# A change to a kernel

A Trainium2 kernel in raw Bass. Each change is traced through the code before it is run; then its result is given, and at the end why.

## The inputs

From the reference program:

~~~python
D_MODEL = 1024
BATCH = 1
SEQ = 256
DEPTH = 2
GRID_W = 64
HEAD_DIM = 64
ROPE_THETA = 10000.0
PLE_DIM = 256
NORM_EPS = 1e-6
NEG_INF = -1e30
Q_BLOCK = 128
A_HEADS = 4
A_Q_RANK = 256
A_KV_RANK = 128
A_NOPE = 64
A_ROPE = 32
A_V = 64
B_HEADS = 4
B_KV_HEADS = 2
C_PATTERNS = ((128, 1), (512, 4), (2048, 16))
C_HEADS_PER_GROUP = 4
C_BLOCK = 64
D_HEADS = 4
D_KV_HEADS = 2
D_HALF_WINDOW = 128
D_BLOCK = 128
N_BRANCHES = 4
BRANCH_WIDTH = 256
A_COLS = A_Q_RANK + A_KV_RANK + A_ROPE
B_COLS = (B_HEADS + 2 * B_KV_HEADS) * HEAD_DIM
C_COLS = len(C_PATTERNS) * 3 * C_HEADS_PER_GROUP * HEAD_DIM
D_COLS = (D_HEADS + 2 * D_KV_HEADS) * HEAD_DIM
GATE_COLS = N_BRANCHES * D_MODEL
IN_COLS = A_COLS + B_COLS + C_COLS + D_COLS + GATE_COLS
SPLIT_POINTS = (A_COLS, A_COLS + B_COLS, A_COLS + B_COLS + C_COLS, A_COLS + B_COLS + C_COLS + D_COLS)
D_FF = 4096
N_EXPERTS = 8
TOP_K = 2
MOE_FF = 3584
MOE_BLOCK = 128
N_DENSE = (DEPTH + 1) // 2
N_MOE = DEPTH // 2
def setup_inputs(seed: int = 0) -> dict:
    key = jax.random.key(seed)
    ks = iter(jax.random.split(key, 32))
    f32 = jnp.float32
    def w(shape, fan_in):
        return jax.random.normal(next(ks), shape, f32) * (fan_in ** -0.5)
    def gain(shape):
        return 1.0 + 0.05 * jax.random.normal(next(ks), shape, f32)
    return {
        "x": jax.random.normal(next(ks), (BATCH, SEQ, D_MODEL), f32),
        "p": jax.random.normal(next(ks), (DEPTH, BATCH, SEQ, PLE_DIM), f32),
        "w_in": w((DEPTH, D_MODEL, IN_COLS), D_MODEL),
        "a_qa_g": gain((DEPTH, A_Q_RANK)),
        "a_kva_g": gain((DEPTH, A_KV_RANK)),
        "a_w_uq": w((DEPTH, A_Q_RANK, A_HEADS * (A_NOPE + A_ROPE)), A_Q_RANK),
        "a_w_ukv": w((DEPTH, A_KV_RANK, A_HEADS * (A_NOPE + A_V)), A_KV_RANK),
        "b_q_g": gain((DEPTH, HEAD_DIM)),
        "b_k_g": gain((DEPTH, HEAD_DIM)),
        "d_sink": 0.5 * jax.random.normal(next(ks), (DEPTH, D_HEADS), f32),
        "w_branch": w((DEPTH, N_BRANCHES, BRANCH_WIDTH, D_MODEL), BRANCH_WIDTH),
        "w_out": w((DEPTH, D_MODEL, D_MODEL), D_MODEL),
        "mix_pre_g": gain((DEPTH, D_MODEL)),
        "mix_post_g": gain((DEPTH, D_MODEL)),
        "ffn_pre_g": gain((DEPTH, D_MODEL)),
        "ffn_post_g": gain((DEPTH, D_MODEL)),
        "ffn_w_gate": w((N_DENSE, D_MODEL, D_FF), D_MODEL),
        "ffn_w_up": w((N_DENSE, D_MODEL, D_FF), D_MODEL),
        "ffn_w_down": w((N_DENSE, D_FF, D_MODEL), D_FF),
        "router_w": w((N_MOE, D_MODEL, N_EXPERTS), D_MODEL),
        "router_b": 0.01 * jax.random.normal(next(ks), (N_MOE, N_EXPERTS), f32),
        "moe_w_gate": w((N_MOE, N_EXPERTS, D_MODEL, MOE_FF), D_MODEL),
        "moe_w_up": w((N_MOE, N_EXPERTS, D_MODEL, MOE_FF), D_MODEL),
        "moe_w_down": w((N_MOE, N_EXPERTS, MOE_FF, D_MODEL), MOE_FF),
        "ple_w_proj": w((DEPTH, PLE_DIM, D_MODEL), PLE_DIM),
        "ple_w_gate": w((DEPTH, D_MODEL, D_MODEL), D_MODEL),
        "ple_post_g": gain((DEPTH, D_MODEL)),
    }
def setup_inputs(seed=0):
    import zlib
    import numpy as np
    out = dict(_drawn_inputs(seed))
    spreads = {}
    factors = {'d_sink': 3.395, 'router_b': 8.0}
    for name, (base, spread) in spreads.items():
        noise = np.random.default_rng([zlib.crc32(name.encode()), seed]).standard_normal(out[name].shape)
        drawn = base * np.exp(spread * noise) if base else spread * noise
        out[name] = __import__('jax').numpy.asarray(drawn.astype(out[name].dtype))
    for name, factor in factors.items():
        out[name] = (out[name] * factor).astype(out[name].dtype)
    return out
~~~

## The kernel

This version passes the check below. Parts that the changes do not touch are left out, as marked.

~~~python
from contextlib import ExitStack
import numpy as np
import concourse.bass as bass
from concourse import mybir
ALU = mybir.AluOpType
ACT = mybir.ActivationFunctionType
AX = mybir.AxisListType
F32 = mybir.dt.float32
F32R = mybir.dt.float32r
I32 = mybir.dt.int32
P = 128
D_MODEL, SEQ, DEPTH = 1024, 256, 2
NT = SEQ // P
# ... lines 14 to 26 left out
D_FF, MOE_FF, N_EXPERTS = 4096, 3584, 8
CAP = P
# ... lines 29 to 44 left out
def constants():
    c = np.zeros((P, CONST_W), np.float32)
# ... lines 47 to 52 left out
    put("iota", np.broadcast_to(p.astype(np.float32), (P, P)))
    put("iota8", np.broadcast_to(np.tile(np.arange(8, dtype=np.float32), NT), (P, NT * 8)))
# ... lines 55 to 73 left out
BRANCH_ID = {"A": 0, "B": 1, "C": 2, "D": 3}
WIDE_Z = [(B0, 512), (A0, B0 - A0), (D0, 512), (C0, 512)]
NARROW_Z = [(c, 256) for c in range(C0 + 512, D0, 256)]
def mixer_steps():
    zn = [("z", s) for s in NARROW_Z]
    steps = [("z", s) for s in WIDE_Z] + [("norm_b",), ("rope", "Bq"), ("rope", "Bk"), zn[0]]
    steps += [("swap", "Bq"), ("swap", "Bk"), ("norm_a",), zn[1], ("swap", "An")]
    fillers = {("B", 0): [zn[2], ("project_a",), zn[3]], ("B", 1): zn[4:5], ("B", 2): zn[5:6], ("B", 3): zn[6:7]}
    staged = {("B", 1): "Aq", ("B", 2): "Ak", ("B", 3): "C0q", ("A", 0): "Dq", ("A", 1): "Dk", ("A", 2): "C0k",
# ... lines 83 to 86 left out
    for j, (b, h) in enumerate(heads):
# ... lines 88 to 90 left out
        if b == "B":
            steps += fillers[(b, h)]
        else:
            steps += [("fill", fill)]
            if (b, h) == ("C", 0):
                steps += [("more", j, b, h)]
            steps += [("fill", fill + 1)]
            fill += 2
        steps += [("turn", j, b, h)]
        last_of_branch = h == 3
        if not last_of_branch:
            steps += [("score", j + 1) + heads[j + 1]]
        steps += [("pv", j, b, h)]
        if b == "C" and not last_of_branch:
            steps += [("more", j + 1) + heads[j + 1]]
        if item:
            steps += [("swap", item)]
        if last_of_branch and j + 1 < len(heads):
            steps += [("score", j + 1) + heads[j + 1]]
    steps += [("fill", u) for u in range(fill, 32)]
    return steps
MIXER = mixer_steps()
NSETS = {"A": 1, "B": 1, "C": 2, "D": 1}
JOBS = [(s[2], s[3]) for s in MIXER if s[0] == "score"]
SET0 = [sum(NSETS[b] for b, _ in JOBS[:j]) for j in range(len(JOBS) + 1)]
SETS = SET0[-1]
# ... lines 117 to 122 stand in the diff
    for layer in range(DEPTH):
        order += [(layer, kind, t) for kind in ("low_q", "low_kv") for t in range(NT)]
        order += [(layer, kind, t) for t in range(NT) for kind in ("post", "fpre")]
        order += [(layer, "fpost", t) for t in range(NT)]
        for t in range(NT):
            order += [(layer, "ple", t)] + ([(layer + 1, "pre", t)] if layer + 1 < DEPTH else [])
    return {k: n for n, k in enumerate(order)}
STAT = statistics()
def exchange_uses():
    uses = []
    def add(layer, *name):
        uses.append((layer,) + name)
    for layer in range(DEPTH):
        for s in MIXER:
            if s[0] == "z":
                for t in range(NT if s[1] in WIDE_Z else 1):
                    add(layer, "z", s[1][0], t)
            elif s[0] == "swap":
                for i in range(2 if s[1] in ("Aq", "Ak", "An") else 1):
                    add(layer, "swap", s[1], i)
            elif s[0] == "project_a":
                for t in range(NT):
                    add(layer, "qa", t)
                    add(layer, "kva", t)
            elif s[0] == "turn":
                for g in range(NSETS[s[2]]):
# ... lines 149 to 165 left out
def z_block(column):
    return [c for c, w in WIDE_Z + NARROW_Z if c <= column < c + w][0]
# ... lines 168 to 193 left out
class ExpertPass:
    def __init__(self, sem, tag, slots, loads0):
        self.slots, self.loads0 = slots, loads0
        self.first_row = 0 if tag == "moe" else N_EXPERTS
# ... lines 198 to 208 left out
def for_chunks(engine, chunk):
# ... lines 210 to 217 left out
    with engine.Fori(1, N_EXPERTS) as e:
        expert(e)
def ring_plan():
    plan, at, loops = {}, 0, {}
    for layer in range(DEPTH):
        for s in MIXER:
# ... lines 224 to 227 left out
            if s[0] == "fill" and s[1] % 8 == 0:
# ... lines 229 to 232 left out
                plan[at] = (layer, "branch", b)
# ... lines 234 to 238 left out
        at += (D_FF if layer % 2 == 0 else N_EXPERTS * MOE_FF) // CW * 3
# ... lines 240 to 253 left out
ALL_CHUNKS = N_EXPERTS * E_CHUNKS
def trunk(nc, args):
# ... lines 256 to 260 left out
    with ctx:
# ... lines 262 to 290 left out
        rtr_b = sb("rtr_b", [P, NT, 8])
        sumsq = sb("sumsq", [P, len(STAT)])
        var = sb("var", [P, len(STAT)])
        rstd = sb("rstd", [P, len(STAT)])
        sumsq_b = sb("sumsq_b", [P, NT, 6])
        var_b = sb("var_b", [P, NT, 6])
        rstd_b = sb("rstd_b", [P, NT, 6])
        minus_half = sb("minus_half", [P, NT * 6])
        peak = sb("peak", [P, 2, NT, 2])
        top = sb("top", [P, 2, NT])
        bias = sb("bias", [P, 2, NT])
        total = sb("total", [P, 2, NT])
        sunk = sb("sunk", [P, 2, NT])
        inv = sb("inv", [P, 2, NT])
        egate = sb("egate", [P, 2, SEQ])
        def carve(start=0):
            at = [start]
            def take(n):
                at[0] += n
                assert at[0] <= WORK
                return work[:, at[0] - n:at[0]]
            return take
        take = carve()
        z = take(NT * GATE0).rearrange("p (t c) -> p t c", t=NT)
        qaT = take(4 * SEQ).rearrange("p (b s) -> p b s", b=4)
        kaT = take(4 * SEQ).rearrange("p (b s) -> p b s", b=4)
# ... lines 317 to 323 stand in the diff
        oT = oT.rearrange("p (b s) -> p b s", b=NK)
        qcT = take(6 * SEQ).rearrange("p (b s) -> p b s", b=6)
        kT = take(2 * SEQ).rearrange("p (b s) -> p b s", b=2)
        kcT = take(8 * SEQ).rearrange("p (b s) -> p b s", b=8)
        NPT = 3
        pT = take(NPT * 2 * SEQ).rearrange("p (n k s) -> p n k s", n=NPT, k=NT)
        kva = take(NT * 512).rearrange("p (t c) -> p t c", t=NT)
        staged = take(2 * NT * 384).rearrange("p (n t c) -> p n t c", n=2, t=NT)
        rot = take(2 * 384).rearrange("p (n c) -> p n c", n=2)
        qa_sb = xn[:, :, 0:384]
        mergedT = xn[:, :, :].rearrange("p t (b s) -> p (t b) s", s=SEQ)
        zT_hi = nc.alloc_sbuf_tensor_at("zT_hi", [P, NK, SEQ], F32R, offset=hT_at)
        zT_lo = rounded("zT_lo", 13376, [P, NK, SEQ])
        z_hi_w = rounded("z_hi_w", 15424, [P, 2, SLOT])
        on_qa, on_heads, on_kc = [rounded(f"narrow_hi{at}", at, [P, NK, CW]) for at in (7488, 16448, 19520)]
        NARROW_HI = [on_qa, on_kc, on_heads, on_kc, on_heads, on_kc, on_heads]
        gate_hi_low = rounded("gate_hi_low", 12096, [P, NT, 4, P])[:, :, :, :]
        gate_hi_b = rounded("gate_hi_b", 0, [P, NT, GATE0])[:, :, B0:C0].rearrange("p t (k c) -> p t k c", k=4)
        up_gate_hi_w = rounded("up_gate_hi_w", 0, [P, 4, SLOT])
        halved = work[:, 0:2048].rearrange("p (t d) -> p t d", t=NT)
        ple_tmp = work[:, 2048:4096].rearrange("p (t d) -> p t d", t=NT)
        weight_hi_w = rounded("weight_hi_w", 5120, [P, 4, SLOT])
        junk = work[:, 4096:4096 + D_MODEL]
        down_hi_w = rounded("down_hi_w", 8192, [P, 2, SLOT])
        down_lo_w = rounded("down_lo_w", 12288, [P, 2, SLOT])
        hidden_hi = rounded("hidden_hi", 16384, [P, 4, SEQ])
        hidden_lo = rounded("hidden_lo", 17408, [P, 4, SEQ])
        take = carve(18432)
        hidden = take(2 * SEQ)
        silu = take(4 * SEQ)
# ... lines 354 to 359 left out
        tokens_hi = rounded("tokens_hi", 20992, [P, NK, CAP])
        tokens_lo = rounded("tokens_lo", 22016, [P, NK, CAP])
        y_sb, token_rows = work[:, 23040:24064], work[:, 24064:25088]
        back_sb = work[:, 13312:17408].rearrange("p (t n d) -> p t n d", t=NT, n=2)
        take = carve(25088)
        p_sb = take(NT * PLE_DIM).rearrange("p (t c) -> p t c", t=NT)
        pleT = take(2 * SEQ).rearrange("p (k s) -> p k s", k=2)
# ... lines 367 to 370 left out
        take = carve(small_at)
        lg = take(NT * 8).rearrange("p (t e) -> p t e", t=NT)
        eq = take(NT * 8).rearrange("p (t e) -> p t e", t=NT)
        idx = take(NT * 8).rearrange("p (t e) -> p t e", t=NT)
        first = take(NT * 8).rearrange("p (t e) -> p t e", t=NT)
        second = take(NT * 8).rearrange("p (t e) -> p t e", t=NT)
        chosen = take(NT * 8).rearrange("p (t e) -> p t e", t=NT)
        rank = take(3 * 8).rearrange("p (t e) -> p t e", t=3)
        row_f = take(2 * NT).rearrange("p (n t) -> p n t", n=2)
        rt = take(NT * 8).rearrange("p (n t) -> p n t", t=NT)
        overflow_f = take(8)
        pick = take(NT * CAP).rearrange("p (t n) -> p t n", t=NT)
        overflow = sb("overflow", [P, 1], I32)
        row_at = sb("row_at", [P, 2, NT], I32)
        slot_rows = nc.dram_tensor("expert_slot_rows", ((2 * N_EXPERTS + 1) * CAP, D_MODEL), F32, kind="Internal").ap()
        by_expert = slot_rows.rearrange("(e s) d -> e s d", s=CAP)
# ... lines 387 to 414 left out
        unit_ready, egate_done, unit_done = sem("unit_ready"), sem("gate_exp_ready"), sem("unit_merged")
# ... lines 416 to 422 left out
        proj_in, rows_zero, rows_zeroed = sem("proj_weights_loaded"), sem("zero_row_ready"), sem("token_rows_zeroed")
# ... lines 424 to 428 left out
        weight_hi, weight_split = sem("weight_hi_ready"), sem("weight_split")
# ... lines 430 to 446 left out
        def stream_slot(layer, n):
            if n < len(NARROW_Z):
                return WHERE[(layer, "z") + NARROW_Z[n] + (0,)], slice(0, CW)
            order, c = divmod(n - len(NARROW_Z), 8)
# ... lines 451 to 461 left out
        def released(pos):
# ... lines 463 to 466 left out
            if kind == "gate":
                order = BRANCH_ORDER.index("ABCD"[what[2]])
                return unit_ready, UNITS * layer + 8 * order + 2 * what[3] + 2
            if kind == "branch":
                return unit_ready, UNITS * layer + 8 * BRANCH_ORDER.index("ABCD"[what[2]]) + 8
# ... lines 472 to 478 left out
        def _(sp):
            w_in_v = [w_in[l].rearrange("(k p) c -> p k c", p=P) for l in range(DEPTH)]
            def load(pos):
# ... lines 482 to 495 left out
                else:
                    dst = dst.rearrange("p (k c) -> p k c", k=2)
                    if kind == "branch":
# ... lines 499 to 512 left out
            def loop_ended(run):
                if run is ffn:
# ... lines 515 to 531 left out
            def expert_load(run, j, b, e, c):
                if isinstance(b, int) and b == 0:
                    if run is main_pass:
# ... lines 535 to 542 left out
            def all_expert_loads(run):
# ... lines 544 to 551 left out
                for j in range(RING):
                    expert_load(run, j, 0, 0, 0)
                    if j == 1 and run is main_pass:
                        sp.wait_ge(unit_ready, UNITS * DEPTH)
# ... lines 556 to 559 left out
                with sp.Fori(1, N_EXPERTS) as e:
# ... lines 561 to 563 left out
                for j in (4, 5):
                    expert_load(run, j, ALL_CHUNKS - 1, N_EXPERTS - 1, E_CHUNKS - 1)
# ... lines 566 to 605 left out
        def _(pool):
# ... lines 607 to 610 left out
                    return
                if n >= 2:
                    last_layer, last = divmod(n - 2, 5)
                    if last in (0, 2):
                        pool.wait_ge(xn_done, 2 * NT * last_layer + NT * (last // 2) + NT)
                    else:
                        pool.wait_ge(x_done, X_COUNT(last_layer, {1: 0, 3: 1, 4: 2}[last], NT - 1))
                pool.dma_start(gain[:, n % 2, :], gains[n].partition_broadcast(P)).then_inc(gain_in[n % 2], 16)
            def load_params(layer):
                if layer:
                    pool.wait_ge(staged_done, len(STAGED) * layer)
                    pool.wait_ge(ex_done, USE[(layer - 1, "kva", NT - 1)] + 1)
                    pool.wait_ge(prob_done, len(JOBS) * layer)
                    pool.wait_ge(exp_done, len(JOBS) * layer)
                pool.dma_start(gain_a[:, 0:256], a_qa_g[layer].partition_broadcast(P)).then_inc(params_in, 16)
                pool.dma_start(gain_a[:, 256:384], a_kva_g[layer].partition_broadcast(P)).then_inc(params_in, 16)
                for h in range(6):
                    g = b_q_g if h < 4 else b_k_g
                    pool.dma_start(gain_b[:, h, :], g[layer].partition_broadcast(P)).then_inc(params_in, 16)
                pool.dma_start(sink[:, :], d_sink[layer].partition_broadcast(P)).then_inc(params_in, 16)
                pool.dma_start(w_uq[:, :, :], a_w_uq[layer].rearrange("(k p) c -> p k c", p=P)).then_inc(params_in, 16)
                pool.dma_start(w_ukv[:, :], a_w_ukv[layer]).then_inc(params_in, 16)
            def stat(layer, kind, t, width=D_MODEL):
                n = STAT[(layer, kind, t)]
                pool.wait_ge(sq_done, n + 1)
                step.up(nc.gpsimd.tensor_scalar(var[:, n:n + 1], sumsq[:, n:n + 1], 1.0 / width, EPS, ALU.mult, ALU.add))
# ... lines 637 to 642 stand in the diff
                stat(0, "pre", t)
            load_gain(1)
            load_params(0)
            for t in range(NT):
                pool.dma_start(rtr_b[:, t, :], router_b[0].partition_broadcast(P)).then_inc(params_in, 16)
            pool.dma_start(rtr_w[:, :, :], router_w[0].rearrange("(k p) e -> p k e", p=P)).then_inc(params_in, 16)
            for layer in range(DEPTH):
                load_gain(5 * layer + 2)
                for s in MIXER:
                    if s[0] == "norm_b":
                        pool.wait_ge(sqb_done, layer + 1)
                        fl = lambda a: a[:, :, :].rearrange("p t h -> p (t h)")
                        step.up(nc.gpsimd.tensor_scalar(fl(var_b), fl(sumsq_b), 1.0 / HD, EPS, ALU.mult, ALU.add))
                        step.wait(pool)
                        nc.gpsimd.tensor_tensor(fl(rstd_b), fl(var_b), minus_half[:, :], ALU.pow).then_inc(rstdb_done, 1)
                    if s[0] == "norm_a":
# ... lines 659 to 670 stand in the diff
                load_gain(5 * layer + 3)
# ... lines 672 to 683 stand in the diff
                        for n in range(2):
                            nc.gpsimd.indirect_dma_start(slot_rows, bass.IndirectOffsetOnAxis(ap=row_at[:, n, t:t + 1], axis=0),
                                                         xn[:, t, :], None).then_inc(rows_scattered, 16)
                    pool.wait_ge(moe_done, 1)
                    for t in range(NT):
                        for n in range(2):
                            nc.gpsimd.indirect_dma_start(back_sb[:, t, n, :], None, slot_rows,
                                                         bass.IndirectOffsetOnAxis(ap=row_at[:, n, t:t + 1], axis=0)).then_inc(rows_back[t], 16)
                for t in range(NT):
                    stat(layer, "fpost", t)
                load_gain(5 * layer + 5)
                for t in range(NT):
                    stat(layer, "ple", t)
                    if layer + 1 < DEPTH:
                        stat(layer + 1, "pre", t)
                load_gain(5 * layer + 6)
        @block.tensor
        def _(pe):
            mm = nc.tensor.matmul
            def bank_for(layer, *name):
                n = USE[(layer,) + name]
                if n >= EXCHANGE:
                    pe.wait_ge(ex_done, n - EXCHANGE + 1)
                return ps[:, n % EXCHANGE, :]
            def emptied(layer, *name):
                pe.wait_ge(ex_done, USE[(layer,) + name] + 1)
# ... lines 710 to 788 left out
            def values(b, h, g, kt):
                if b == "A":
                    return kva[:, kt, h * P + A_NOPE:(h + 1) * P]
                c = {"B": B0 + 6 * HD + (h // 2) * HD, "D": D0 + 6 * HD + (h // 2) * HD,
                     "C": C0 + g * 12 * HD + 8 * HD + h * HD}[b]
                return z[:, kt, c:c + HD]
            def feed_forward(body, more=None):
# ... lines 796 to 819 left out
                if more is not None:
                    down(-1)
                gate_up(1)
                down(0, first=more is None)
# ... lines 824 to 835 left out
            def turn_tokens(run, e):
                pe.wait_ge(run.rows_in, 16 * (e if run is main_pass else e + 1))
# ... lines 838 to 842 left out
            def gather_first(run):
                pe.wait_ge(first_picked, 1)
                for half in range(2):
                    for i in range(4):
                        c = (4 * half + i) * P
                        for t in range(NT):
                            m = mm(GATHER[half][:, i * P:(i + 1) * P], xn[:, t, c:c + P], pick[:, t, :],
# ... lines 850 to 865 left out
            def expert_chunk(run):
                def chunk(b, e, c):
# ... lines 868 to 888 left out
                    elif c == "last":
                        with pe.If(e < N_EXPERTS - 1):
# ... lines 891 to 899 left out
            def experts(run):
                if run is main_pass:
                    gather_first(run)
                else:
                    pe.wait_ge(main_pass.y_ready, N_EXPERTS)
# ... lines 905 to 928 left out
            for layer in range(DEPTH):
                turn_split_tile(layer, "pre", xn, 0)
                for step_number, s in enumerate(MIXER):
                    if s[0] == "z":
# ... lines 933 to 952 left out
                        else:
                            n = NARROW_Z.index(s[1])
# ... lines 955 to 976 left out
                    elif s[0] == "score":
                        _, j, b, h = s
                        if h == 0:
                            emptied(layer, "swap", {"A": "Ak", "B": "Bk", "C": "C2k", "D": "Dk"}[b], 1 if b == "A" else 0)
# ... lines 981 to 983 left out
                    elif s[0] == "turn":
                        _, j, b, h = s
                        pe.wait_ge(prob_done, len(JOBS) * layer + j + 1)
# ... lines 987 to 993 left out
                    elif s[0] == "pv":
                        _, j, b, h = s
                        if h % 2 == 0:
                            pair = (len(JOBS) * layer + j) // 2
# ... lines 998 to 1007 left out
                    elif s[0] == "fill":
# ... lines 1009 to 1011 left out
                        wait_from(pe, unit_done, UNITS * layer + u - 1)
                        bank = ps[:, 6 + u % 2, :]
                        pe.wait_ge(stream_split, STREAM * layer + len(NARROW_Z) + u + 1)
                        hi, lo = gate_hi(u), stream_lo(layer, len(NARROW_Z) + u)
# ... lines 1016 to 1019 left out
                        pos = WHERE[(layer, "branch", n)]
                        loaded(pe, pos)
                        pe.wait_ge(o_done, len(JOBS) // 2 * layer + 2 * (order + 1))
# ... lines 1023 to 1026 left out
                        m.then_inc(unit_ready, 1)
                for t in range(NT):
                    if t == 1:
                        pe.wait_ge(unit_done, UNITS * (layer + 1))
# ... lines 1031 to 1088 left out
        def _(act):
# ... lines 1090 to 1113 left out
            def merged_his(layer, u):
                act.wait_ge(unit_done, UNITS * layer + u + 1)
# ... lines 1116 to 1126 left out
            def stream_his(layer, n):
                u = n - len(NARROW_Z)
                if 2 < n < len(NARROW_Z):
                    act.wait_ge(ex_ready, Z_DONE[(layer, NARROW_Z[n - 2][0])] + 1)
                if u == 0:
                    act.wait_ge(ex_ready, USE[(layer, "kva", NT - 1)] + 1)
                if u == 1:
                    act.wait_ge(pv_done, SETS * layer + SET0[4])
                if u > 1:
                    act.wait_ge(unit_ready, UNITS * layer + u - 1)
                loaded(act, stream_slot(layer, n)[0])
                if u < 0:
                    copy(NARROW_HI[n][:, :, :], stream_full(layer, n)).then_inc(stream_hi, 1)
                else:
                    copy(gate_hi(u), quartered(stream_full(layer, n))).then_inc(stream_hi, 1)
# ... lines 1142 to 1202 left out
            def turned_his(run, b):
                act.wait_ge(run.turned, b + 1)
                copy(hidden_hi[:, :, 0:CAP], TURN_BANK.rearrange("p (j n) -> p j n", j=E_BLOCKS)).then_inc(run.turned_hi, 1)
# ... lines 1206 to 1210 left out
            def fetch_rows(run, e):
                act.dma_start(token_rows, by_expert[run.first_row + e]).then_inc(run.rows_in, 16)
            def keep_result(run, e):
# ... lines 1214 to 1216 left out
                act.dma_start(by_expert[run.first_row + e], y_sb).then_inc(run.y_stored, 16)
            def expert_chunk(run):
                def chunk(b, e, c):
                    no_chunk_before = isinstance(b, int) and b == 0
                    no_expert_before = isinstance(e, int)
                    split_before = no_chunk_before and run is main_pass
# ... lines 1223 to 1229 left out
                    if c == 2:
                        if no_expert_before and run is main_pass:
# ... lines 1232 to 1248 left out
            def expert_pass(run):
# ... lines 1250 to 1254 left out
                keep_result(run, N_EXPERTS - 1)
            def results_kept(run):
                act.wait_ge(run.y_stored, 16 * N_EXPERTS)
                act.wait_ge(run.rows_in, 16 * (N_EXPERTS if run is main_pass else N_EXPERTS + 1))
# ... lines 1259 to 1262 left out
            for layer in range(DEPTH):
# ... lines 1264 to 1272 left out
                for s in MIXER:
                    if s[0] == "z":
                        c, w = s[1]
                        if s[1] in WIDE_Z:
                            i = WIDE_Z.index(s[1])
                            if i + 1 == len(WIDE_Z):
                                stream_his(layer, 0)
# ... lines 1280 to 1284 left out
                        else:
                            stream_his(layer, NARROW_Z.index(s[1]) + 1)
# ... lines 1287 to 1292 left out
                                square((layer, kind, t), z[:, t, a:a + width], egate[:, 0, 0:width])
                    elif s[0] == "swap":
                        swapped(layer, s[1])
                    elif s[0] == "project_a":
                        for t in range(NT):
                            bank = taken(layer, "qa", t)
                            if t == 0:
                                act.wait_ge(ex_ready, USE[(layer, "kva", 0)] + 1)
                            copy(qa_sb[:, t, :], bank[:, 0:384]).then_inc(ex_done, 1)
                            bank = taken(layer, "kva", t)
                            copy(kva[:, t, :], bank).then_inc(ex_done, 1)
                    elif s[0] == "score":
                        _, j, b, h = s
                        n, i = len(JOBS) * layer + j, j % 2
                        scale = (A_QK if b == "A" else HD) ** -0.5
                        act.wait_ge(bias_done, n + 1)
                        for t in range(NT):
                            e = probs[:, i, t, 0:NSETS[b], :]
                            ins = activation(e, e, ACT.Exp, bias=bias[:, i, t:t + 1], scale=scale, accum_out=total[:, i, t:t + 1])
                        if b == "D":
                            ins = activation(sunk[:, i, :], bias[:, i, :], ACT.Exp, bias=sink[:, h:h + 1])
                        ins.then_inc(exp_done, 1)
                    elif s[0] == "turn":
                        _, j, b, h = s
                        for g in range(NSETS[b]):
                            bank = taken(layer, "turn", j, g)
# ... lines 1319 to 1324 stand in the diff
                        for hh in range(2):
                            for t in range(NT):
# ... lines 1327 to 1339 stand in the diff
                            weight_his(layer, "out", OUT_SPLITS.index(u))
                merged_his(layer, UNITS - 1)
                weight_his(layer, "out", 3)
                if layer % 2 == 0:
                    up_gate_his(0, 0)
                else:
                    for j in (0, 1):
                        expert_his(main_pass, 0, j)
                for t in range(NT):
                    act.wait_ge(mix_done, NT * layer + t + 1)
                    square((layer, "post", t), acc(t).rearrange("p b c -> p (b c)"), junk)
                    if t == 1:
                        turned_input(layer, 0)
                    act.wait_ge(x_done, X_COUNT(layer, 0, t))
                    square((layer, "fpre", t), x[:, t, :], junk)
                if layer % 2:
                    copy(lg[:, 0, :], taken(layer, "logits", 0)[:, 0:8]).then_inc(ex_done, 1)
                    plain_turned(layer)
                    activation(first_part, taken(layer, "proj", 0, 0), ACT.Copy, scale=0.5).then_inc(ex_done, 1)
                turned_input(layer, 1)
                if layer % 2:
                    for j in (2, 3):
                        expert_his(main_pass, 0, j)
                if layer % 2 == 0:
                    silus(0)
                    with act.Fori(1, FF_BODIES - 1) as body:
                        silus(body)
                    silus(FF_BODIES - 1, last=True)
                    act.wait_ge(ffn.down_done, N_FFN_BLOCKS)
                    for t in range(NT):
                        square((layer, "fpost", t), acc(t).rearrange("p b c -> p (b c)"), junk)
# ... lines 1371 to 1424 left out
        def _(dve):
# ... lines 1426 to 1465 left out
            def stream_los(layer, n):
                u = n - len(NARROW_Z)
                dve.wait_ge(stream_hi, STREAM * layer + n + 1)
                if u < 0:
                    v.tensor_tensor(stream_lo(layer, n), stream_full(layer, n), NARROW_HI[n][:, :, :], ALU.subtract)\
                        .then_inc(stream_split, 1)
                else:
                    v.tensor_tensor(quartered(stream_lo(layer, n)), quartered(stream_full(layer, n)), gate_hi(u), ALU.subtract)\
                        .then_inc(stream_split, 1)
# ... lines 1475 to 1478 left out
            def rotate(src, dst, table, t, heads, groups):
# ... lines 1480 to 1485 left out
                link(v.tensor_tensor(a, src, cos.unsqueeze(1).broadcast_to([P, heads, width]), ALU.mult))
                for g in range(groups):
                    for i in range(2):
                        to = slice((2 * g + i) * half, (2 * g + i + 1) * half)
                        of = slice((2 * g + 1 - i) * half, (2 * g + 2 - i) * half)
                        link(v.tensor_tensor(b[:, :, to], src[:, :, of], sin[:, to].unsqueeze(1).broadcast_to([P, heads, half]), ALU.mult))
                if dst is None:
# ... lines 1493 to 1503 left out
            def rope(layer, item):
# ... lines 1505 to 1508 left out
                if b == "A":
                    for t in range(NT):
# ... lines 1511 to 1517 left out
                        else:
                            src = z[:, t, A_Q_RANK + A_KV_RANK:B0].unsqueeze(1)
                            one, two = rotate(src, None, "a", t, 1, 1)
                            link(v.tensor_tensor(rv[:, :, A_NOPE:A_QK], one.broadcast_to([P, A_HEADS, A_ROPE]),
                                                 two.broadcast_to([P, A_HEADS, A_ROPE]), ALU.add))
# ... lines 1523 to 1528 left out
                heads = 4 if item[-1] == "q" or b == "C" else 2
                if b == "C":
                    col = C0 + int(item[1]) * 12 * HD + (4 * HD if item[2] == "k" else 0)
                    dve.wait_ge(ex_done, Z_DONE[(layer, z_block(col))] + 1)
                else:
                    col = (B0 if b == "B" else D0) + (4 * HD if item[1] == "k" else 0)
                    if b == "D":
                        dve.wait_ge(ex_done, Z_DONE[(layer, D0)] + 1)
                for t in range(NT):
                    src = z[:, t, col:col + heads * HD].rearrange("p (h d) -> p h d", h=heads)
                    one, two = rotate(src, None, "axial" if b == "B" else "full", t, heads, 2 if b == "B" else 1)
# ... lines 1540 to 1547 left out
                        last = v.tensor_tensor(dst, one, two, ALU.add)
                    elif b in "BD":
                        for i in range(2):
                            last = v.tensor_tensor(dst[:, 1 - i], one[:, i], two[:, i], ALU.add)
                    else:
                        pairs = lambda a: a.rearrange("p (u i) d -> p i u d", i=2)
                        for i in range(2):
                            last = v.tensor_tensor(pairs(dst)[:, 1 - i], pairs(one)[:, i], pairs(two)[:, i], ALU.add)
                    if t == 0:
                        link(last)
                last.then_inc(staged_done, 1)
            def softmax(layer, j, b, h):
                i, n = j % 2, len(JOBS) * layer + j
                scale = (A_QK if b == "A" else HD) ** -0.5
                if n >= 2:
                    l0, jj = divmod(n - 2, len(JOBS))
                    dve.wait_ge(ex_ready, USE[(l0, "turn", jj, NSETS[JOBS[jj][0]] - 1)] + 1)
                for g in range(NSETS[b]):
                    k = SETS * layer + SET0[j] + g
                    dve.wait_ge(scored, k + 1)
                    for t in range(NT):
                        s = ps[:, 4 + t, 0:SEQ]
                        e, m = probs[:, i, t, g, :], peak[:, i, t, g:g + 1]
                        if b in "AB":
                            ins = v.tensor_scalar(e, s, 1.0, None, ALU.mult, ALU.max, accum_out=m)
                        else:
# ... lines 1574 to 1579 stand in the diff
                    link(v.tensor_reduce(top[:, i, :], peak[:, i, :, :], AX.X, ALU.max))
                    src = top[:, i, :]
                if b == "D":
                    link(v.tensor_scalar(top[:, i, :], src, scale, sink[:, h:h + 1], ALU.mult, ALU.max))
# ... lines 1584 to 1589 stand in the diff
                link(v.reciprocal(inv[:, i, :], total[:, i, :]))
                for t in range(NT):
                    e = probs[:, i, t, 0:NSETS[b], :]
                    ins = v.tensor_scalar(e, e, inv[:, i, t:t + 1], None, ALU.mult)
                ins.then_inc(prob_done, 1)
            def up_gate_los(i, body):
                for n in range(2):
                    slot = ring_slot(3 * i + n)
                    dve.wait_ge(ffn.up_gate_hi, 4 * body + 2 * i + n + 1)
                    v.tensor_tensor(ring_lo[:, slot, :], ring[:, slot, :], up_gate_hi_w[:, 2 * i + n, :], ALU.subtract)\
                        .then_inc(ffn.up_gate_split, 1)
            def hiddens(body, last=False):
                block0 = body * FF_BLOCKS
                for j in range(FF_BLOCKS):
                    if j % 2 == 0:
                        dve.wait_ge(ffn.down_hi, body * 2 + j // 2 + 1)
                        wait_from(dve, ffn.down_done, block0 + j - 2)
                        v.tensor_tensor(down_lo_w[:, j // 2, :], ring[:, ring_slot(3 * (j // 2) + 2), :], down_hi_w[:, j // 2, :],
                                        ALU.subtract).then_inc(ffn.down_split, 1)
                    h, hi, lo = hidden[:, j % 2, :], hidden_hi[:, j, :], hidden_lo[:, j, :]
                    dve.wait_ge(ffn.silu_ready, block0 + j + 1)
                    wait_from(dve, ffn.down_done, block0 + j - 3)
                    wait_from(dve, ffn.hidden_ready, block0 + j)
                    v.tensor_tensor(h, silu[:, j, :], ps[:, j, 0:SEQ], ALU.mult).then_inc(ffn.hidden_step, 1)
                    steps = block0 * 2 + 2 * j
                    dve.wait_ge(ffn.hidden_step, steps + 1)
# ... lines 1616 to 1638 left out
            def turned_los(run, b):
                dve.wait_ge(run.turned_hi, b + 1)
                v.tensor_tensor(hidden_lo[:, :, 0:CAP], TURN_BANK.rearrange("p (j n) -> p j n", j=E_BLOCKS),
                                hidden_hi[:, :, 0:CAP], ALU.subtract).then_inc(run.turned_split, 1)
# ... lines 1643 to 1647 left out
            def first_pick():
                for t in range(NT):
                    ins = v.tensor_scalar(pick[:, t, :], iota, rank[:, t, 0:1], chosen[:, t, 0:1], ALU.is_equal, ALU.mult)
                ins.then_inc(first_picked, 1)
            def find_rows():
                link(v.scalar_tensor_tensor(out=idx, in0=iota8, scalar=float(CAP), in1=rank[:, 0:NT, :], op0=ALU.mult, op1=ALU.add))
                link(v.tensor_scalar(eq, rank[:, 0:NT, :], float(CAP), float((N_EXPERTS - 1) * CAP), ALU.is_ge, ALU.mult))
# ... lines 1655 to 1659 left out
            def expert_chunk(run):
                def chunk(b, e, c):
                    no_chunk_before = isinstance(b, int) and b == 0
                    no_expert_before = isinstance(e, int)
                    split_before = no_chunk_before and run is main_pass
# ... lines 1665 to 1681 left out
            def expert_pass(run):
                if run is main_pass:
# ... lines 1684 to 1693 left out
            def route():
                bc = lambda a: a.unsqueeze(2).broadcast_to([P, NT, 8])
# ... lines 1696 to 1714 left out
            def check_overflow():
                r = lambda n: rt[:, n, :]
                link(v.tensor_scalar(overflow_f, rank[:, 2, :], float(CAP), None, ALU.is_gt))
                link(v.tensor_reduce(r(0)[:, 0:1], overflow_f, AX.X, ALU.max))
                v.tensor_copy(overflow[:, :], r(0)[:, 0:1]).then_inc(overflow_ready, 1)
            for layer in range(DEPTH):
# ... lines 1721 to 1729 left out
                for s in MIXER:
# ... lines 1731 to 1733 left out
                    elif s[0] == "z":
                        stream_los(layer, NARROW_Z.index(s[1]) + 1 if s[1] in NARROW_Z else 0)
                    if s[0] == "norm_b":
# ... lines 1737 to 1739 left out
                            q = z[:, t, B0:B0 + 6 * HD]
                            link(v.tensor_tensor(rot[:, 0, :], q, q, ALU.mult))
                            ins = v.tensor_reduce(sumsq_b[:, t, :], rot[:, 0, :].rearrange("p (h d) -> p h d", h=6), AX.X, ALU.add)
                            if t == 0:
                                link(ins)
                        ins.then_inc(sqb_done, 1)
                        dve.wait_ge(rstdb_done, layer + 1)
                        for t in range(NT):
                            q = z[:, t, B0:B0 + 6 * HD].rearrange("p (h d) -> p h d", h=6)
                            link(v.tensor_tensor(q, q, rstd_b[:, t, :].unsqueeze(2).broadcast_to([P, 6, HD]), ALU.mult))
                            link(v.tensor_tensor(q, q, gain_b[:, :, :], ALU.mult))
                    elif s[0] == "norm_a":
                        r = stage(layer, "An")
                        for t in range(NT):
                            for kind, a, w in (("low_q", 0, A_Q_RANK), ("low_kv", A_Q_RANK, A_KV_RANK)):
                                k = STAT[(layer, kind, t)]
                                dve.wait_ge(rstd_done, STAT[(layer, "low_kv", NT - 1)] + 1)
                                ins = v.scalar_tensor_tensor(out=r[:, t, a:a + w], in0=z[:, t, a:a + w], scalar=rstd[:, k:k + 1],
                                                             in1=gain_a[:, a:a + w], op0=ALU.mult, op1=ALU.mult)
                        ins.then_inc(staged_done, 1)
                    elif s[0] == "rope":
                        rope(layer, s[1])
                    elif s[0] == "score":
                        softmax(layer, *s[1:])
                    elif s[0] == "fill":
# ... lines 1765 to 1772 stand in the diff
                        ins = v.scalar_tensor_tensor(out=gated, in0=e, scalar=1.0, in1=up, op0=ALU.add, op1=ALU.mult)
                        if u < 8:
                            ins.then_inc(unit_done, 1)
# ... lines 1776 to 1781 stand in the diff
                            weight_los(layer, "out", OUT_SPLITS.index(u))
                merged_los(layer, UNITS - 1)
                weight_los(layer, "out", 3)
                if layer % 2 == 0:
                    up_gate_los(0, 0)
                else:
                    for j in (0, 1):
                        expert_los(main_pass, 0, j)
                flat = lambda t: acc(t).rearrange("p b c -> p (b c)")
                for t in range(NT):
                    dve.wait_ge(mix_done, NT * layer + t + 1)
                    residual(layer, "post", 1, t, flat(t), post_tmp[:, t, :])
                    if t == 1 and layer % 2 == 0:
                        tile_los(layer, "fpre", 0)
                    normed(layer, "fpre", 2, t)
                if layer % 2 == 0:
                    tile_los(layer, "fpre", 1)
                    hiddens(0)
                    with dve.Fori(1, FF_BODIES - 1) as body:
                        hiddens(body)
                    hiddens(FF_BODIES - 1, last=True)
                    dve.wait_ge(ffn.down_done, N_FFN_BLOCKS)
                    for t in range(NT):
                        residual(layer, "fpost", 3, t, flat(t), post_tmp[:, t, :])
                else:
# ... lines 1807 to 1860 left out
~~~

## The check

Each version is built for the chip and then run in the instruction-level simulator with its race detector on. The run must end, and the outputs must be finite and agree with the reference within bounds. A version can fail by a data race, a semaphore race, a deadlock, NaN or inf, wrong values, a read of memory that it has not written, or a refusal by the build. The simulator fills memory that was never written with NaN and refuses most reads of bytes that still belong to an earlier tile.

## Change 1, to the kernel above

~~~diff
--- before.py
+++ after.py
@@ -117,6 +117,12 @@
 UNITS = 32
 STREAM = len(NARROW_Z) + UNITS
 OUT_SPLITS = (25, 27, 29)
+def odd_unit_before(j, branch):
+    return None if branch == "B" else 2 * (j - 4) + 1
+def odd_unit_after(j, branch):
+    u = 2 * (j - 3) + 1
+    return u if 0 < u < 2 * (len(JOBS) - 4) else None
+LATE_ODD = tuple(u for u in range(2 * (len(JOBS) - 4), UNITS) if u % 2)
 STAGED = [s[1] for s in MIXER if s[0] == "rope" or s == ("swap", "An")]
 def statistics():
     order = [(0, "pre", t) for t in range(NT)]
@@ -317,7 +323,7 @@
         qT = take(2 * SEQ).rearrange("p (b s) -> p b s", b=2)
         probs = take(2 * NT * 2 * SEQ).rearrange("p (j t g s) -> p j t g s", j=2, t=NT, g=2)
         lowT = take(4 * SEQ).rearrange("p (b s) -> p b s", b=4)
-        take(SEQ)
+        zeros = take(SEQ)
         take(NK * SEQ)
         oT = take(NK * SEQ)
         post_tmp = oT.rearrange("p (t d) -> p t d", t=NT)
@@ -637,6 +643,7 @@
                 step.wait(pool)
                 nc.gpsimd.tensor_tensor(rstd[:, n:n + 1], var[:, n:n + 1], minus_half[:, 0:1], ALU.pow).then_inc(rstd_done, 1)
             load_gain(0)
+            nc.gpsimd.memset(zeros, 0.0).then_inc(rows_zero, 1)
             step.up(nc.gpsimd.memset(minus_half[:, :], -0.5))
             step.wait(pool)
             for t in range(NT):
@@ -659,12 +666,17 @@
                         for kind, width in (("low_q", A_Q_RANK), ("low_kv", A_KV_RANK)):
                             for t in range(NT):
                                 stat(layer, kind, t, width)
+                if layer == 0:
+                    pool.wait_ge(rows_zero, 1)
+                    for e in range(2 * N_EXPERTS + 1):
+                        pool.wait_ge(unit_ready, e + 1)
+                        pool.dma_start(by_expert[e].rearrange("s (q c) -> s q c", q=4), zeros.unsqueeze(1).broadcast_to([P, 4, SEQ]))\
+                            .then_inc(rows_zeroed, 16)
+                    pool.wait_ge(rows_zeroed, 16 * (2 * N_EXPERTS + 1))
                 pool.wait_ge(unit_ready, UNITS * (layer + 1))
                 p_v = p_in[layer, 0].rearrange("(a t c) e -> c a t e", t=NT, c=2)
                 for c in range(2):
                     pool.dma_start(p_sb[64 * c:64 * c + 64], p_v[c]).then_inc(p_loaded, 16)
-                if layer == 0:
-                    nc.gpsimd.memset(pick[:, :, :], 0.0).then_inc(rows_zero, 1)
                 for t in range(NT):
                     stat(layer, "post", t)
                     stat(layer, "fpre", t)
@@ -672,12 +684,6 @@
                 if layer + 1 < DEPTH:
                     load_params(layer + 1)
                 load_gain(5 * layer + 4)
-                if layer == 0:
-                    pool.wait_ge(rows_zero, 1)
-                    for e in range(2 * N_EXPERTS + 1):
-                        pool.dma_start(by_expert[e].rearrange("s (q c) -> s q c", q=4),
-                                       pick.rearrange("p t n -> p (t n)").unsqueeze(1).broadcast_to([P, 4, NT * CAP]))                            .then_inc(rows_zeroed, 16)
-                    pool.wait_ge(rows_zeroed, 16 * (2 * N_EXPERTS + 1))
                 if layer % 2:
                     pool.wait_ge(rows_known, 1)
                     for t in range(NT):
@@ -1319,6 +1325,9 @@
                             n = SETS * layer + SET0[j] + g
                             wait_from(act, pv_done, n - NPT + 1)
                             copy(pT[:, n % NPT, :, :], bank.rearrange("p (k s) -> p k s", k=NT)).then_inc(ex_done, 1)
+                        u = odd_unit_after(j, b)
+                        if u is not None and u > 1:
+                            stream_his(layer, len(NARROW_Z) + u)
                     elif s[0] == "pv" and s[3] % 2:
                         _, j, b, h = s
                         act.wait_ge(pv_done, SETS * layer + SET0[j + 1])
@@ -1327,13 +1336,15 @@
                                 ins = copy(oT[hh * HD:(hh + 1) * HD, 2 * BRANCH_ID[b] + h // 2, t * P:(t + 1) * P],
                                            O_BANK[t * HD:(t + 1) * HD, hh, :])
                         ins.then_inc(o_done, 1)
+                        if (b, h) == ("B", 3):
+                            stream_his(layer, len(NARROW_Z) + 1)
                     elif s[0] == "fill":
                         u = s[1]
-                        if u + 1 < UNITS:
-                            stream_his(layer, len(NARROW_Z) + u + 1)
                         act.wait_ge(unit_ready, UNITS * layer + u + 1)
                         wait_from(act, unit_done, UNITS * layer + u - 1)
                         activation(egate[:, u % 2, :], ps[:, 6 + u % 2, 0:SEQ], ACT.Tanh, scale=0.5).then_inc(egate_done, 1)
+                        if u % 2 == 0 and u + 2 < UNITS or u + 2 in LATE_ODD:
+                            stream_his(layer, len(NARROW_Z) + u + 2)
                         if u > UNITS - NK:
                             merged_his(layer, u - 1)
                         if u in OUT_SPLITS:
@@ -1574,6 +1585,8 @@
                             ins = v.tensor_tensor_reduce(out=e, in0=s, in1=mask[:, g if b == "C" else 2, t, :], scale=1.0,
                                                          scalar=-3.0e38, op0=ALU.add, op1=ALU.max, accum_out=m)
                     ins.then_inc(score_read, 1)
+                    if b == "C" and g == 0 and odd_unit_before(j, b) is not None:
+                        stream_los(layer, len(NARROW_Z) + odd_unit_before(j, b))
                 dve.wait_ge(score_read, SETS * layer + SET0[j + 1])
                 src = peak[:, i, :, 0]
                 if b == "C":
@@ -1584,6 +1597,8 @@
                     v.tensor_scalar(bias[:, i, :], top[:, i, :], -1.0, None, ALU.mult).then_inc(bias_done, 1)
                 else:
                     v.tensor_scalar(bias[:, i, :], src, -scale, None, ALU.mult).then_inc(bias_done, 1)
+                if b != "C" and odd_unit_before(j, b) is not None:
+                    stream_los(layer, len(NARROW_Z) + odd_unit_before(j, b))
                 dve.wait_ge(exp_done, n + 1)
                 if b == "D":
                     link(v.tensor_tensor(total[:, i, :], total[:, i, :], sunk[:, i, :], ALU.add))
@@ -1765,8 +1780,6 @@
                         u = s[1]
                         n, c = UNITS * layer + u, u % 8
                         e = egate[:, u % 2, :]
-                        if u + 1 < UNITS:
-                            stream_los(layer, len(NARROW_Z) + u + 1)
                         dve.wait_ge(egate_done, n + 1)
                         up = ps[:, 6 + u % 2, SEQ:2 * SEQ]
                         gated = mergedT[:, c, :] if u < 8 else e
@@ -1776,6 +1789,8 @@
                         else:
                             link(ins)
                             v.tensor_tensor(mergedT[:, c, :], mergedT[:, c, :], e, ALU.add).then_inc(unit_done, 1)
+                        if u % 2 == 0 and u + 2 < UNITS or u + 2 in LATE_ODD:
+                            stream_los(layer, len(NARROW_Z) + u + 2)
                         if u > UNITS - NK:
                             merged_los(layer, u - 1)
                         if u in OUT_SPLITS:
~~~

### Trace

1. Hunks in order.
- Helpers: `odd_unit_before`, `odd_unit_after`, `LATE_ODD`.
- SBUF: the unnamed `take(SEQ)` becomes `zeros`.
- Pool start: memset of `zeros`, incrementing `rows_zero`.
- Pool after the mixer's stats in layer 0: 17 DMAs from `zeros` to `by_expert`, paced by `unit_ready`. The `pick` memset and the late zeroing block go.
- ACT: `stream_his` for odd units moves to "turn", unit 1 to the B3 "pv", and even and late odd units to after the tanh.
- DVE: `stream_los` moves into `softmax` for odd units and to the end of fill for the rest.

2. Is every unit split exactly once and in order? `stream_hi` and `stream_split` are counted by n+1, so order matters. There are 16 jobs, and job j >= 4 has fills 2(j-4) and 2(j-4)+1. NARROW_Z has (2304-512)/256 = 7 entries, so narrow z number 6 produces n = 7, which is unit 0. ACT then does unit 1 at pv 3, unit 2 after fill 0, unit 3 at turn 4 and unit 4 after fill 2. At the end, turn 14 gives 23, fill 22 gives 24, fill 23 gives 25 (in LATE_ODD), turn 15 gives u = 25, which is not below 24 and so is None. Fills 24 to 29 give 26 to 31. This is 0..31 without a gap.

3. DVE: softmax 4 gives unit 1, fill 0 gives 2, softmax 5 gives 3, softmax 15 gives 23, fills 22 and 23 give 24 and 25, and fill 29 gives 31. The order matches ACT, and the counts repeat in layer 1 with `STREAM * layer`. The suspicion of a miscount closes.

4. Does a cycle arise through the odd units? Softmax j waits for unit 2(j-4)+1, made by ACT at turn j-1, which precedes score j on ACT. That `stream_his` waits for `unit_ready` u-1, the count left by the odd fill of job j-1, which PE issues before turn j-1. For unit 1 the wait is `pv_done` >= SET0[4] = 4, already met at pv 3. No cycle.

5. Does C's two-set softmax cycle? In C0 DVE blocks at g = 1 on `scored`, which "more" raises after fill u. PE fill u needs unit u split (after fill u-2) and unit u-2 done, both earlier. Fill u+1 uses the unit split at g = 0. No cycle.

6. Does the earlier even split need a ring load that is too late? `stream_his(8o)` now stands after fill 8o-2. The branch chunk before it is released at `unit_ready` 8o, when PE finishes unit 8o-1. If the load of unit 8o needs that slot, PE must run fill 8o-1 while ACT waits. That fill needs unit 8o-3 done and unit 8o-1 split in the earlier softmax. Both hold, so PE advances. The exact ring lines are left out, but this worst arrangement is live.

7. Buffers of the split: `gate_hi` for even units appears to be `gate_hi_low`, for odd ones the B columns of z. Unit 1 still waits for the B pv reads, and for u > 1 the wait on unit u-2 remains inside `stream_his`. `stream_los` follows `stream_hi`, inheriting that protection. Moving the calls opens no reuse gap.

8. `zeros` in words: z takes 2*3744 = 7488; qaT reaches 8512, kaT 9536, qT 10048, probs 12096, lowT 13120. So `zeros` is [13120, 13376). `zT_lo` starting at 13376 agrees. `gate_hi_low` covers [12096, 13120), adjacent but disjoint.

9. First reader of `zeros`: Pool waits `rows_zero` >= 1 before the DMAs. The memset covers all 256 columns, the source broadcasts to [P, 4, 256], and by_expert[e] is viewed as [128, 4, 256]. Shapes match, SBUF is DMA-readable, and 17*16 increments meet the final wait. The removed `pick` memset served only the old source; `first_pick` writes both t rows in full before the gather.

10. Does another name write these bytes while the DMAs read? `weight_hi_w = rounded("weight_hi_w", 5120, [P, 4, SLOT])`. SLOT is 2048: `down_hi_w` at 8192 with two slots ends at `down_lo_w`, 12288, and that ends at `hidden_hi`, 16384. Thus `weight_hi_w` covers [5120, 13312), and slot 3 is [11264, 13312). It overlaps `zeros` on [13120, 13312), 192 words.

11. Slot 3's writer is ACT: `merged_his(layer, UNITS - 1)` then `weight_his(layer, "out", 3)`. The body of `weight_his` is left out. Four out chunks against four slots, with the last held until unit 31 because it also covers `gate_hi_low`, support chunk 3 landing in slot 3. The shown guard is `unit_done` at 32 in layer 0.

12. Does `unit_done` order the zeroing reads? The 17th DMA is issued once `unit_ready` >= 17, which orders its start only. Its completion appears in `rows_zeroed`, awaited by Pool alone. Pool then waits `unit_ready` 32 itself; its next signals, p_loaded and the post and fpre stats, come after. ACT's write need not follow any of them. The Trainium skill's "DMA: Bandwidth & Descriptors" names the completion semaphore as the ordering available, and issue is not completion. So the read and the ACT write are unordered, though about fifteen units separate them in usual timing.

13. Later overlaps: `down_lo_w` [12288, 16384) also covers `zeros`, but the layer 0 FFN follows the post residual, which needs Pool's post stat, after the `rows_zeroed` wait. That closes. The previous source `pick` lay in the small region, clear of slot 3.

14. Pool's progress: the 17 waits need unit_ready 1 to 17, and PE's units need nothing further from Pool beyond norms already served. `load_gain(3)` stays after the post stats. No hang.

15. Split order, liveness and shapes hold. The remaining fault is the ACT write of out slot 3 over `zeros` with no wait on `rows_zeroed`. A race detector working by order should report it in layer 0. The doubts are the unseen body of `weight_his` and a detector that sees only overlap in time. The forecast is a data race.

Verdict before the run: it fails with a data race (chance of passing: 33 in 100).

### Result

The version failed with a data race.

~~~text
RaceCondition: Single-core race (core 0)
WRITE(weight_hi_w_87) without proper synchronization with prior op READ(work_54) that updates token_rows_zeroed to 272, but this WRITE only waited on token_rows_zeroed >= 0. The prior op is SDMA packets on SWDGE queue 0 (qPoolDynamic) engines 0,1,2,3,4,5,6,7,8,9,10,11,12,13,14,15 (#33 on engine 0).
Prior Instruction I-862 :  PL DMACopy wait:S[unit_ready]>=17 out=[dt.float32@expert_slot_rows_set+2097152:[[256, 512], [1, 1], [1, 256]]] in=[dt.float32@work_54_set+13120:[[26432, 128], [0, 4], [1, 256]]] queue=qPoolDynamic mode=Copy oob_is_err=True cce_op=AluOpType.bypass single_packet=False ant_dge_precooked=False  update:S[token_rows_zeroed]+=16
Current Instruction I-8631 : ACT TensorCopy wait:S[slot2_loaded]>=112 out=[dt.float32r@weight_hi_w_87_set+6144:[[8192, 128], [1, 2048]]] in=[dt.float32@ring_49_set+4096:[[12288, 128], [1, 2048]]]  update:S[weight_hi_ready]++1
~~~

## Trying a fix

Steps 10 to 12 found this fault. The write at `weight_hi_w` +6144 spans work words 11264 to 13312; I-862 is the 17th zeroing DMA, reading 256 words from 13120. ACT waited for none of the 272 in `token_rows_zeroed`, so it must wait for all before chunk 3.

~~~diff
--- before.py
+++ after.py
@@ -1351,4 +1351,5 @@
                             weight_his(layer, "out", OUT_SPLITS.index(u))
                 merged_his(layer, UNITS - 1)
+                act.wait_ge(rows_zeroed, 16 * (2 * N_EXPERTS + 1))
                 weight_his(layer, "out", 3)
                 if layer % 2 == 0:
~~~

The full count of 272 puts every read of `zeros` before the ACT write. Pool needs only `unit_ready` 17 for its last zeroing DMA, and ACT reaches this wait after unit 31, so no cycle forms. In layer 1 the count already stands. Later layer 0 writes over `zeros` follow Pool's post stat. The remaining risk is a second fault in left-out lines or in layer 1, which the first run did not reach. Chance of passing: 84 in 100.

The patched version passed the check.

The run confirms that ACT's wait for all of `rows_zeroed` closes the reported race and that no second fault appears in either layer; the patched version was not run on a chip. The patch cures the fault and keeps every move of the change. It gives up one overlap: in layer 0, ACT's chunk 3 write and the ACT work behind it cannot start before the last zeroing DMA has landed. In layer 1 the wait is already met.

## Why change 1 failed

The deciding rule, in the Trainium skill's "DMA: Bandwidth & Descriptors" and borne out by the message, is that a DMA's issue does not order a compute engine's later access after that DMA; the DMA's full completion count does, awaited by that engine or by one it then waits for. Before the change the source was `pick`, and its DMAs were issued only after the post and fpre stats, whose squares ACT computes after chunk 3, so ACT's write needed no such wait. Step 13 places `pick` clear of slot 3, which rests on the left-out `small_at`. A chip lacks this order as well, so a late DMA could copy weights into rows meant to be zero (not run).

The trace in hindsight. Steps 10 to 12 decided it, and the message confirms both ranges and the missing wait on ACT's side; that Pool alone waits for the full count is read from the printed code. Step 11 rested on the left-out body of `weight_his`, inferring that chunk 3 lands in slot 3; `+6144` settles that. Step 15's doubt about a detector that sees only overlap in time is settled too, since the report rests on missing semaphore order. Step 6 rested partly on left-out ring lines and step 7 on the left-out `gate_hi`; the patched version keeps those moves and passes, which supports both.

To carry over. When a DMA's source moves into a region that later buffers overlie, work out the word ranges and check that each write there is ordered after the DMA's completion, for example by the writer's own wait for the full count or through another engine that has waited for it (step 13), not just after the event that let the DMA be issued.
